# A change to a kernel

A Trainium2 kernel in Tile. Each change is traced through the code before it is run; then its result is given, and at the end why.

## The reference

~~~python
import math
import jax, jax.numpy as jnp
from jax import lax
import numpy as np
D_MODEL = 1024
BATCH = 1
SEQ = 1024
DEPTH = 2
BLOCK_Q = 128
EPS = 1e-6
MLA_HEADS = 6
MLA_Q_LORA = 384
MLA_KV_LORA = 256
MLA_NOPE = 64
MLA_ROPE = 32
MLA_V = 64
ROPE_THETA = 10000.0
DSA_HEADS = 5
DSA_DIM = 64
IDX_HEADS = 8
IDX_DIM = 64
DSA_TOPK = 256
SB_HEADS = 5
SB_DIM = 64
REL_BUCKETS = 32
REL_MAX_DIST = 128
D_FF = -(-8 * D_MODEL // (3 * 256)) * 256
PLE_DIM = 256
MIX_WIDTH = MLA_HEADS * MLA_V + DSA_HEADS * DSA_DIM + SB_HEADS * SB_DIM
IN_SPLITS = (MLA_Q_LORA, MLA_KV_LORA, MLA_ROPE,
             DSA_HEADS * DSA_DIM, DSA_DIM, DSA_DIM,
             IDX_HEADS * IDX_DIM, IDX_DIM, IDX_HEADS,
             SB_HEADS * SB_DIM, SB_HEADS * SB_DIM, SB_HEADS * SB_DIM)
D_IN = sum(IN_SPLITS)
kernel_name = "hybrid_mla_dsa_stickbreak_trunk"
def rms_norm(x, g):
    xf = x.astype(jnp.float32)
    y = xf * lax.rsqrt(jnp.mean(xf * xf, axis=-1, keepdims=True) + EPS)
    return (y * g.astype(jnp.float32)).astype(x.dtype)
def apply_rope(x, pos):
    half = x.shape[-1] // 2
    inv = ROPE_THETA ** (-jnp.arange(half, dtype=jnp.float32) / half)
    ang = pos.astype(jnp.float32)[:, None] * inv[None, :]
    cos = jnp.cos(ang)[None, :, None, :].astype(x.dtype)
    sin = jnp.sin(ang)[None, :, None, :].astype(x.dtype)
    x1, x2 = x[..., :half], x[..., half:]
    return jnp.concatenate([x1 * cos - x2 * sin, x1 * sin + x2 * cos], axis=-1)
def t5_bucket(dist):
    max_exact = REL_BUCKETS // 2
    d = jnp.maximum(dist, 1).astype(jnp.float32)
    large = max_exact + (jnp.log(d / max_exact) / math.log(REL_MAX_DIST / max_exact)
                         * (REL_BUCKETS - max_exact)).astype(jnp.int32)
    large = jnp.minimum(large, REL_BUCKETS - 1)
    return jnp.where(dist < max_exact, dist, large)
def mixer_block(q0, pos, mla_q, mla_k, mla_v, dsa_q, dsa_k, dsa_v,
                idx_q, idx_k, idx_w, sb_q, sb_k, sb_v, rel_bias, topk):
    B = mla_q.shape[0]
    sl = lambda a: lax.dynamic_slice_in_dim(a, q0, BLOCK_Q, axis=1)
    qpos = q0 + jnp.arange(BLOCK_Q, dtype=jnp.int32)
    causal = pos[None, :] <= qpos[:, None]
    strict = pos[None, :] < qpos[:, None]
    s = jnp.einsum('bqhd,bkhd->bhqk', sl(mla_q), mla_k).astype(jnp.float32) * (MLA_NOPE + MLA_ROPE) ** -0.5
    s = jnp.where(causal[None, None], s, -jnp.inf)
    pr = jax.nn.softmax(s, axis=-1).astype(mla_v.dtype)
    o_mla = jnp.einsum('bhqk,bkhd->bqhd', pr, mla_v).reshape(B, BLOCK_Q, MLA_HEADS * MLA_V)
    ilog = jnp.einsum('bqhd,bkd->bqhk', sl(idx_q), idx_k) * IDX_DIM ** -0.5
    isc = jnp.einsum('bqhk,bqh->bqk', jax.nn.relu(ilog), sl(idx_w)).astype(jnp.float32)
    isc = jnp.where(causal[None], isc, -jnp.inf)
    _, sel = lax.top_k(isc, topk)
    valid = sel <= qpos[None, :, None]
    gather = jax.vmap(lambda a, i: a[i])
    kg = gather(dsa_k, sel)
    vg = gather(dsa_v, sel)
    bias = rel_bias[t5_bucket(jnp.maximum(qpos[None, :, None] - sel, 0))]
    a = (jnp.einsum('bqhd,bqjd->bhqj', sl(dsa_q), kg).astype(jnp.float32) * DSA_DIM ** -0.5
         + jnp.transpose(bias, (0, 3, 1, 2)).astype(jnp.float32))
    a = jnp.where(valid[:, None], a, -jnp.inf)
    pa = jax.nn.softmax(a, axis=-1).astype(vg.dtype)
    o_dsa = jnp.einsum('bhqj,bqjd->bqhd', pa, vg).reshape(B, BLOCK_Q, DSA_HEADS * DSA_DIM)
    z = jnp.einsum('bqhd,bkhd->bhqk', sl(sb_q), sb_k).astype(jnp.float32) * SB_DIM ** -0.5
    m = strict[None, None]
    l1m = jnp.where(m, jax.nn.log_sigmoid(-z), 0.0)
    suffix = lax.cumsum(l1m, axis=3, reverse=True) - l1m
    w = jnp.where(m, jnp.exp(jax.nn.log_sigmoid(z) + suffix), 0.0).astype(sb_v.dtype)
    o_sb = jnp.einsum('bhqk,bkhd->bqhd', w, sb_v).reshape(B, BLOCK_Q, SB_HEADS * SB_DIM)
    return jnp.concatenate([o_mla, o_dsa, o_sb], axis=-1)
def setup_inputs(seed: int = 0) -> dict:
    key = jax.random.key(seed)
    ks = jax.random.split(key, 18)
    f32 = jnp.float32
    nrm = lambda k, shape, scale: jax.random.normal(k, shape, f32) * scale
    gain = lambda k, shape: 1.0 + 0.05 * jax.random.normal(k, shape, f32)
    return {
        "x": nrm(ks[0], (BATCH, SEQ, D_MODEL), 1.0),
        "p": nrm(ks[1], (DEPTH, BATCH, SEQ, PLE_DIM), 1.0),
        "w_in": nrm(ks[2], (DEPTH, D_MODEL, D_IN), D_MODEL ** -0.5),
        "attn_norm": gain(ks[3], (DEPTH, D_MODEL)),
        "mla_q_norm": gain(ks[4], (DEPTH, MLA_Q_LORA)),
        "mla_w_uq": nrm(ks[5], (DEPTH, MLA_Q_LORA, MLA_HEADS * (MLA_NOPE + MLA_ROPE)), MLA_Q_LORA ** -0.5),
        "mla_kv_norm": gain(ks[6], (DEPTH, MLA_KV_LORA)),
        "mla_w_ukv": nrm(ks[7], (DEPTH, MLA_KV_LORA, MLA_HEADS * (MLA_NOPE + MLA_V)), MLA_KV_LORA ** -0.5),
        "rel_bias": nrm(ks[8], (REL_BUCKETS, DSA_HEADS), 0.5),
        "w_o": nrm(ks[9], (DEPTH, MIX_WIDTH, D_MODEL), MIX_WIDTH ** -0.5),
        "ffn_norm": gain(ks[10], (DEPTH, D_MODEL)),
        "w_gate": nrm(ks[11], (DEPTH, D_MODEL, D_FF), D_MODEL ** -0.5),
        "w_up": nrm(ks[12], (DEPTH, D_MODEL, D_FF), D_MODEL ** -0.5),
        "w_down": nrm(ks[13], (DEPTH, D_FF, D_MODEL), D_FF ** -0.5),
        "ple_norm": gain(ks[14], (DEPTH, D_MODEL)),
        "w_ple_gate": nrm(ks[15], (DEPTH, D_MODEL, D_MODEL), D_MODEL ** -0.5),
        "w_ple_proj": nrm(ks[16], (DEPTH, PLE_DIM, D_MODEL), PLE_DIM ** -0.5),
        "final_norm": gain(ks[17], (D_MODEL,)),
    }
def reference(x, p, w_in, attn_norm, mla_q_norm, mla_w_uq, mla_kv_norm, mla_w_ukv,
              rel_bias, w_o, ffn_norm, w_gate, w_up, w_down, ple_norm, w_ple_gate,
              w_ple_proj, final_norm):
    B, S, _ = x.shape
    n_blk = S // BLOCK_Q
    topk = min(DSA_TOPK, S // 4)
    pos = jnp.arange(S, dtype=jnp.int32)
    offsets = [int(o) for o in np.cumsum(IN_SPLITS)[:-1]]
    starts = jnp.arange(n_blk, dtype=jnp.int32) * BLOCK_Q
    h = x
    for i in range(DEPTH):
        hn = rms_norm(h, attn_norm[i])
        proj = hn @ w_in[i]
        (c_q, c_kv, k_rope, dq, dk, dv, iq, ik, iw, sq, sk, sv) = jnp.split(proj, offsets, axis=-1)
        q = (rms_norm(c_q, mla_q_norm[i]) @ mla_w_uq[i]).reshape(B, S, MLA_HEADS, MLA_NOPE + MLA_ROPE)
        q = jnp.concatenate([q[..., :MLA_NOPE], apply_rope(q[..., MLA_NOPE:], pos)], axis=-1)
        kv = (rms_norm(c_kv, mla_kv_norm[i]) @ mla_w_ukv[i]).reshape(B, S, MLA_HEADS, MLA_NOPE + MLA_V)
        kr = apply_rope(k_rope[:, :, None, :], pos)
        mla_k = jnp.concatenate([kv[..., :MLA_NOPE],
                                 jnp.broadcast_to(kr, (B, S, MLA_HEADS, MLA_ROPE))], axis=-1)
        mla_v = kv[..., MLA_NOPE:]
        dsa_q = dq.reshape(B, S, DSA_HEADS, DSA_DIM)
        idx_q = iq.reshape(B, S, IDX_HEADS, IDX_DIM)
        idx_w = iw * IDX_HEADS ** -0.5
        sb_q = sq.reshape(B, S, SB_HEADS, SB_DIM)
        sb_k = sk.reshape(B, S, SB_HEADS, SB_DIM)
        sb_v = sv.reshape(B, S, SB_HEADS, SB_DIM)
        blocks = lax.map(lambda q0: mixer_block(q0, pos, q, mla_k, mla_v, dsa_q, dk, dv,
                                                idx_q, ik, idx_w, sb_q, sb_k, sb_v,
                                                rel_bias, topk), starts)
        mix = jnp.transpose(blocks, (1, 0, 2, 3)).reshape(B, S, MIX_WIDTH)
        h = h + mix @ w_o[i]
        hf = rms_norm(h, ffn_norm[i])
        h = h + (jax.nn.silu(hf @ w_gate[i]) * (hf @ w_up[i])) @ w_down[i]
        g = jax.nn.sigmoid(rms_norm(h, ple_norm[i]) @ w_ple_gate[i])
        h = h + g * (p[i] @ w_ple_proj[i])
    return rms_norm(h, final_norm)
_drawn_inputs = setup_inputs
def setup_inputs(seed=0):
    import zlib
    import numpy as np
    out = dict(_drawn_inputs(seed))
    spreads = {}
    factors = {'mla_q_norm': 8.0, 'mla_kv_norm': 6.962, 'ple_norm': 5.027}
    for name, (base, spread) in spreads.items():
        noise = np.random.default_rng([zlib.crc32(name.encode()), seed]).standard_normal(out[name].shape)
        drawn = base * np.exp(spread * noise) if base else spread * noise
        out[name] = __import__('jax').numpy.asarray(drawn.astype(out[name].dtype))
    for name, factor in factors.items():
        out[name] = (out[name] * factor).astype(out[name].dtype)
    return out
~~~

## The kernel

This version passes the check below. Parts that the changes do not touch are left out, as marked.

~~~python
import math
from contextlib import ExitStack, contextmanager
import concourse.bass as bass
import concourse.tile as tile
from concourse import mybir
from concourse._compat import with_exitstack
F32 = mybir.dt.float32
R = mybir.dt.float32r
BF = mybir.dt.bfloat16
I32 = mybir.dt.int32
AF = mybir.ActivationFunctionType
ALU = mybir.AluOpType
AX = mybir.AxisListType
T = 1024
D = 1024
DT = D // 128
NT = T // 128
DEPTH = 2
HALF = 512
# ... lines 20 to 30 left out
D_IN = 2664
FIRST = ((O_DQ + 256, O_DQ + 320), (O_IK, O_IK + 64))
MIX_ORDER = (6, 7, 0, 1, 2, 3, 4, 5)
TC_ARGS = {"schedule_with_timeline_sim": True}
MANUAL = {mybir.EngineType.PE}
TOPK_RATE = (1.1, 1.2)
BUBBLE = 6
NORM_LATER = 1
PTS, AS, VS = 2, 2, 2
WR, WH, WL, ACTS, TMPS, MIXS = 3, 2, 2, 26, 3, 2
FASTEST = 0.3
CUT = 3
PIECE = 256
VAL_AT = 6
STEP_W, STEPS = (4.0, 1.0), (220, 380)
SPARSE_W = 1.0
NORM_AT = (8, 5)
BIAS_AT = 60
DELAY, PAUSE = 24, 6
AHEAD, EVAC = -3000, -1000
LAG = (3, 3)
DENSE = {"in": 1188, "full": 2622, "last": 2028}
ATT = (256, 500, 356, 400)
TOPK_W = (51, 157)
def f32(ap):
    return ap.bitcast(F32)
def weave(main, side, main_total, side_total, finished, clock):
    credit, left, side_left = 0.0, float(main_total), float(side_total)
    for w in main:
        credit += w * min(side_left / max(left, 1.0), FASTEST)
        while credit > 0:
            v = next(side, -1)
            if v is None:
                credit = 0.0
            elif v < 0:
                side_left = credit = 0.0
            else:
                credit -= v
                side_left = max(side_left - v, 0.0)
        left -= w
    idle = 0
    while not finished():
        idle = idle + 1 if next(side, 0) is None else 0
        clock[0] += 10000 * (idle == 1)
        assert idle < 3
@with_exitstack
def trunk(ctx: ExitStack, tc, x, p, w_in, attn_norm, mla_q_norm, mla_w_uq, mla_kv_norm, mla_w_ukv,
          rel_bias, w_o, ffn_norm, w_gate, w_up, w_down, ple_norm, w_ple_gate, w_ple_proj, final_norm,
          rope, buckets, swap, out):
    nc = tc.nc
    PE, ACT, DVE, POOL = nc.tensor, nc.scalar, nc.vector, nc.gpsimd
    def pool(name, bufs=1, **kw):
        return ctx.enter_context(tc.tile_pool(name=name, bufs=bufs, **kw))
    const = pool("const")
    wp = pool("wp", 2)
    dp = pool("dp", 2)
# ... lines 87 to 93 stand in the diff
    def S_tile():
        return psS.tile([128, 2, HALF], F32, name="S")
    def T_tile():
        return psT.tile([128, HALF], F32, name="T")
    def D_tile():
        return psD.tile([128, HALF], F32, name="D")
    def act_tile(dt=R):
        return dp.tile([128, HALF], dt, name="act", bufs=ACTS)
    def h_tile():
        return dp.tile([128, HALF], F32, name="h", bufs=8)
    def spare_tile(m):
        if m < 6:
            return ap.tile([128, T], F32, name="P" if m < 4 else "A", bufs=4 if m < 4 else 2)[:, :HALF]
        if m == 6:
            return ap.tile([128, T], F32, name="kraw")[:, :HALF]
        return ap.tile([128, NT, 64], F32, name="vraw").rearrange("p t c -> p (t c)")
    def tmp_tile(dt=F32):
        return dp.tile([128, HALF], dt, name="tmp", bufs=TMPS)
    def stage_tile(dt=F32):
        return dp.tile([128, HALF], dt, name="stg", bufs=3)
    def rr_tile():
        return dp.tile([128, HALF], F32, name="rr", bufs=3)
    identF = const.tile([128, 128], F32, name="identF")
    POOL.memset(identF, 0.0)
    POOL.affine_select(identF, identF, pattern=[[-1, 128]], compare_op=ALU.not_equal, fill=1.0,
                       base=0, channel_multiplier=1)
    identB = const.tile([128, 128], BF, name="identB")
    DVE.tensor_copy(identB, identF)
    flipF = tmp_tile()[:, :128]
    POOL.memset(flipF, 0.0)
    POOL.affine_select(flipF, flipF, pattern=[[1, 128]], compare_op=ALU.not_equal, fill=1.0,
                       base=-127, channel_multiplier=1)
    flipR = const.tile([128, 128], R, name="flipR")
    DVE.tensor_copy(flipR, flipF)
    maskF = tmp_tile()[:, :128]
    POOL.memset(maskF, 0.0)
    POOL.affine_select(maskF, maskF, pattern=[[-1, 128]], compare_op=ALU.is_ge, fill=NEG,
                       base=0, channel_multiplier=1)
    maskC = const.tile([128, 128], BF, name="maskC")
    DVE.tensor_copy(maskC, maskF)
    maskS = const.tile([128, 128], BF, name="maskS")
    POOL.memset(maskS, 0.0)
    POOL.affine_select(maskS, maskS, pattern=[[-1, 128]], compare_op=ALU.is_gt, fill=NEG,
                       base=0, channel_multiplier=1)
    ones = const.tile([128, 1], F32, name="ones")
    DVE.memset(ones, 1.0)
    zeros = const.tile([128, 128], F32, name="zeros")
    DVE.memset(zeros, 0.0)
    s_q = const.tile([128, 1], F32, name="s_q")
    DVE.memset(s_q, 0.125)
    s_qk = const.tile([128, 1], F32, name="s_qk")
    DVE.memset(s_qk, 1.0)
    DVE.memset(s_qk[:64], 0.125)
    swp = const.tile([104, 128], F32, name="swp")
    def split_w(raw, hi, lo, *order):
        if order:
# ... lines 150 to 175 left out
    def load_x(half):
        xt = []
        for c in range(2):
            xt.append([])
            for t in range(4):
                r = slice((half * 4 + t) * 128, (half * 4 + t + 1) * 128)
                a = act_tile(F32)
                nc.sync.dma_start(a, x[0, r, c * HALF:(c + 1) * HALF])
                xt[c].append(a)
            if half == 0 and c == 0:
# ... lines 186 to 227 left out
        (px, wx, mx, done), (py, wy, my) = x, y()
# ... lines 229 to 243 left out
    class Norm:
        def __init__(self, n, gain=None, scale=1.0):
            self.n, self.gain, self.scale = n, gain, scale
            self.acc = self.sums = self.rep = None
            self.res, self.pending, self.i = [], [], 0
        def tile(self, src):
            d, self.i = self.i, self.i + 1
            late = self.i > self.n - 2
            if self.gain is not None:
                g = self.gain[:, d:d + 1]
                hi, lo = act_tile(), act_tile()
                with priority(AHEAD if late else EVAC):
                    ACT.activation(hi, src, AF.Copy, scale=g)
                    DVE.scalar_tensor_tensor(lo, src, g, f32(hi), op0=ALU.mult, op1=ALU.subtract)
                self.res.append((hi, lo))
            if self.sums is not None:
                return
            if d == 0:
                self.acc = rr_tile()
                ACT.activation(self.acc, src, AF.Square)
            else:
                with priority(AHEAD if late else 0):
                    sq = tmp_tile()
                    ACT.activation(sq, src, AF.Square)
                    (DVE if late else POOL).tensor_tensor(self.acc, self.acc, sq, op=ALU.add)
# ... lines 269 to 275 left out
        def rstd(self):
            if self.sums is not None:
                ps = self.sums
            else:
                ps = T_tile()
                for t in range(4):
                    PE.matmul(ps[:, t:t + 1], self.acc[:, t * 128:(t + 1) * 128], ones, start=True, stop=True)
            with priority(AHEAD):
# ... lines 284 to 289 left out
                for _ in range(3):
# ... lines 291 to 293 left out
                if self.scale != 1.0:
                    DVE.tensor_scalar(y, y, self.scale, None, op0=ALU.mult)
            return y
        def replicate(self, factor=None):
            ps = T_tile()
# ... lines 299 to 319 left out
    h_d = {i: scratch(f"h{i}", DT, 128, HALF) for i in range(2)}
    sc = {}
    for L in range(DEPTH):
        for i in range(2):
            k = (L, i)
            sc["iq", k] = [scratch(f"iq{L}{i}{j}", 128, HALF) for j in range(4)]
            sc["dq", k] = [scratch(f"dq{L}{i}{j}", 128, HALF) for j in range(3)]
            sc["dk", k] = scratch(f"dk{L}{i}", 64, HALF)
            sc["kr", k] = scratch(f"kr{L}{i}", 32, HALF)
            sc["sb", k] = [scratch(f"sb{L}{i}{j}", 128, HALF) for j in range(SB_H)]
            sc["v", k] = [scratch(f"v{L}{i}{j}", 128, 2, 4, 64) for j in range(3)]
            sc["mq", k] = [scratch(f"mq{L}{i}{j}", 128, HALF) for j in range(MLA_H)]
            sc["mk", k] = [scratch(f"mk{L}{i}{j}", 128, HALF) for j in range(3)]
            sc["mv", k] = [scratch(f"mv{L}{i}{j}", 128, 2, 4, 64) for j in range(3)]
            sc["mix", k] = [scratch(f"mix{L}{i}{j}", 128, HALF) for j in range(DT)]
# ... lines 335 to 337 left out
    def store(dst, src, *key):
        nc.sync.dma_start(dst, src)
        stored[key] = clock[0]
    def values(X, dst, *key):
        ps = T_tile()
# ... lines 343 to 346 left out
        store(dst, v.rearrange("p (h t c) -> p h t c", h=2, t=4), *key)
    def in_projection(L, half, norm, h):
        k = (L, half)
        hn = norm.res
        norm.start(*NORM_AT)
        for d in range(DT):
            nc.sync.dma_start(h_d[half][d], h[d])
        def weights(cols):
            return first_w.pop() if first_w else load_cols([w_in[L, :, a:b] for a, b in cols], DT)
        def evacuate(ps, X, scale=1.0, to=None, then=None):
            m = ps.shape[0]
            def f():
                with priority(EVAC):
                    DVE.scalar_tensor_tensor(X[:m], ps, scale, norm.rep[:m], op0=ALU.mult, op1=ALU.mult)
                if to is not None:
                    kind, j = to
                    store(sc[kind, k][j], X, kind, k, j)
                if then is not None:
                    then()
            norm.when(f)
        def proj(X, cols, *a):
            w = weights(cols)
            ps = D_tile()
# ... lines 370 to 372 left out
        def rotated_keys(X=X):
            ps = T_tile()
            PE.matmul(ps, swp, X[:104], start=True, stop=True)
            cs = tmp_tile()
            nc.sync.dma_start(cs, rope[:, half * HALF:(half + 1) * HALF])
# ... lines 378 to 381 left out
            store(sc["kr", k], kr[64:96], "kr", k)
        def index_weights(X=X):
            ps = T_tile()
# ... lines 385 to 389 left out
        def then(X=X):
            store(sc["dk", k], X[:64], "dk", k)
            after(4, index_weights)
            after(8, rotated_keys)
        px, wx = D_tile(), weights(FIRST)
        py, wy = D_tile()[:104], weights(((O_DK, O_DK + 64), (O_KR, O_KR + 32), (O_IW, O_IW + 8)))
# ... lines 396 to 418 left out
        nq.start(6, 16, rope[:, half * HALF:(half + 1) * HALF])
        for j in range(2):
            yield from proj(stage_tile(), [(O_DQ + 128 * j, O_DQ + 128 * j + 128)], s_q, ("dq", j))
        for j in range(3):
            w = load_cols([mla_w_ukv[L, :, 256 * j:256 * j + 256]], 2, lambda t: t.rearrange(
                "p (i g c) -> p g i c", i=2, g=2), lambda t: t.rearrange("p (g i c) -> p g i c", g=2, i=2))
            for i, kind in enumerate(("mk", "mv")):
                ps = D_tile()
# ... lines 427 to 430 left out
                if kind == "mk":
                    store(sc["mk", k][j], X, "mk", k, j)
                else:
                    after(VAL_AT, lambda X=X, j=j: values(X, sc["mv", k][j], "mv", k, j))
        for hh in range(MLA_H):
# ... lines 436 to 439 left out
            ps = D_tile()
# ... lines 441 to 444 left out
            store(sc["mq", k][hh], X, "mq", k, hh)
        tick(99)
    def layer_rest(L, half):
        k = (L, half)
        mix = {}
        final = L == DEPTH - 1 and half == 1
        for i, j in enumerate(MIX_ORDER):
            if i >= 4:
                a = tmp_tile()
            elif final:
                if i % 2 == 0:
                    pair = ap.tile([128, 2, HALF], F32, name="PT", bufs=PTS)
# ... lines 457 to 465 left out
        norm = Norm(DT, gains["ffn", L])
        def weights(m):
            return load_cols([w_o[L, :, m * 128:(m + 1) * 128]], DT)
        def add(m, ps):
            hm = spare_tile(m) if final else h_tile()
            nc.sync.dma_start(hm, h_d[half][m])
# ... lines 472 to 474 left out
            norm.tile(hm)
        px, wx, py = D_tile(), weights(0), D_tile()
        yield from gemm_pair((px, wx, 0, lambda: add(0, px)), lambda: (py, weights(1), 0), mix, MIX_ORDER, CUT)
        add(1, py)
        for m in range(2, DT):
            w, ps = weights(m), D_tile()
            yield from gemm(ps, w, mix, MIX_ORDER)
            add(m, ps)
        ffn, norm = norm, Norm(DT, gains["ple", L])
# ... lines 484 to 486 left out
        def embedding(pr, j):
            ps = T_tile()
# ... lines 489 to 493 left out
        def down(fs, act):
            def add(m, ps):
                with priority(EVAC):
                    DVE.tensor_add(h[m], h[m], ps)
                if fs[-1] == FT - 1:
                    norm.tile(h[m])
            def weights(m):
                return load_cols([w_down[L, fs[0] * 128:(fs[-1] + 1) * 128, m * 128:(m + 2) * 128]], len(fs))
            w, px, py = weights(0), D_tile(), D_tile()
# ... lines 503 to 505 left out
            for m in range(2, DT):
                if m % 2 == 0:
                    w = weights(m)
                ps = D_tile()
                yield from gemm(ps, w, act, range(len(fs)), m0=(m % 2) * 128)
                add(m, ps)
        for g0 in range(0, FT, FG):
            fs = range(g0, min(g0 + FG, FT))
            act = []
            if fs[-1] == FT - 1:
                pr = wp.tile([128, 4, PLE], F32, name="wr", bufs=WR)
                nc.sync.dma_start(pr, p[L, 0, half * HALF:(half + 1) * HALF].rearrange("(t p) c -> p t c", p=128))
            for f in fs:
# ... lines 519 to 522 left out
                pg = D_tile()
                G, t = tmp_tile(), tmp_tile()
                def gate(pg=pg, G=G, t=t):
                    with priority(EVAC):
                        DVE.tensor_mul(G, pg, ffn.rep)
                        ACT.activation(t, G, AF.Tanh, scale=0.5)
                        DVE.scalar_tensor_tensor(t, t, 1.0, G, op0=ALU.add, op1=ALU.mult)
                        POOL.tensor_tensor(t, t, ffn.rep, op=ALU.mult)
                pu = D_tile()
# ... lines 532 to 550 left out
        ple, last = norm, L == DEPTH - 1
        norm = Norm(DT, None if last else gains["attn", L + 1])
        ple.start(*NORM_AT)
        yield BUBBLE
        def embed(m, g):
            nonlocal wj
            if m % 2 == 0:
                raw = stage_tile()
                nc.sync.dma_start(raw.rearrange("p (k c) -> p k c", k=2),
                                  w_ple_proj[L, :, m * 128:(m + 2) * 128].rearrange("(k p) c -> p k c", p=128))
                wj = split_w(raw, stage_tile(R), stage_tile(R))
            ps = D_tile()
            yield from gemm(ps, [w.rearrange("p (k c) -> p k c", k=2) for w in wj], pT, range(2), m0=(m % 2) * 128)
            with priority(EVAC):
                DVE.scalar_tensor_tensor(g, g, 1.0, ps, op0=ALU.add, op1=ALU.mult)
                DVE.scalar_tensor_tensor(h[m], g, 0.5, h[m], op0=ALU.mult, op1=ALU.add)
            norm.tile(h[m])
            if last:
                ACT.activation(h[m], h[m], AF.Copy, scale=gains["final"][:, m:m + 1])
        wj = None
        gates = []
        def gate(pg):
            g = tmp_tile()
            gates.append(g)
            def f():
                with priority(EVAC):
                    DVE.tensor_mul(g, pg, ple.rep)
                    ACT.activation(g, g, AF.Tanh, scale=0.5)
            ple.when(f)
        def weights(m):
            return load_cols([w_ple_gate[L, :, m * 128:(m + 1) * 128]], DT)
        px, wx, py, wy = D_tile(), weights(0), D_tile(), weights(1)
        yield from gemm_pair((px, wx, 0, lambda: gate(px)), lambda: (py, wy, 0), ple.res, range(DT), CUT)
        gate(py)
        yield from embed(0, gates[0])
        for m in range(2, DT):
            w, pg = weights(m), D_tile()
            yield from gemm(pg, w, ple.res, range(DT))
            gate(pg)
            yield from embed(m - 1, gates[m - 1])
        yield from embed(DT - 1, gates[DT - 1])
        if not last:
            yield from in_projection(L + 1, half, norm, h)
            return
        def piece(t, c, tile):
            ps = tile()
            for d in range(4):
                PE.transpose(ps[:, d * 128:(d + 1) * 128], h[c * 4 + d][:, t * 128:(t + 1) * 128], identF)
            o = act_tile(F32)
            if c:
                ACT.activation(o, ps, AF.Copy, scale=norm.r[:, t:t + 1])
            else:
                DVE.tensor_scalar(o, ps, norm.r[:, t:t + 1], None, op0=ALU.mult)
            tt = half * 4 + t
            nc.sync.dma_start(out[0, tt * 128:(tt + 1) * 128, c * HALF:(c + 1) * HALF], o)
        if half == 0:
            after(4, norm.rstd)
            for i in range(8):
# ... lines 609 to 616 stand in the diff
        k = (L, half)
        nk = HALF * (half + 1)
        tiles = [4 * half + i for i in range(4)]
        itiles = [t for t in tiles if t >= 2]
        off, o = {}, 0
        for t in itiles:
# ... lines 623 to 628 stand in the diff
            t = clock[0]
            while clock[0] - t < PAUSE:
                yield None
        def halves(kind, *j):
            return [(kind, (L, i), *j) for i in range(half + 1)]
        def fetch_k(srcs):
            raw = ap.tile([128, T], F32, name="kraw")
            for i in range(half + 1):
                for r0, s in srcs((L, i)):
                    nc.sync.dma_start(raw[r0:r0 + s.shape[0], i * HALF:(i + 1) * HALF], s)
            def f():
                kh, kl = ap.tile([128, T], R, name="kh"), ap.tile([128, T], R, name="kl")
                split(raw[:, :nk], kh[:, :nk], kl[:, :nk])
                return kh, kl
            return f
        def fetch_q(src):
            raw = ap.tile([128, HALF], F32, name="qraw")
            nc.sync.dma_start(raw[:64], src)
            nc.sync.dma_start(raw[64:], src)
            def f():
                qs = ap.tile([128, HALF], R, name="qh", bufs=2)
                ACT.copy(qs, raw)
                DVE.tensor_sub(qs[64:], raw[64:], f32(qs[64:]))
                return qs
            return f
        def fetch_v(kind, j, i2):
            raw = ap.tile([128, NT, 64], F32, name="vraw")
            n = 4 * (half + 1)
            for i in range(half + 1):
                nc.sync.dma_start(raw[:, 4 * i:4 * i + 4, :], sc[kind, (L, i)][j][:, i2])
            def f():
                V = ap.tile([128, NT, 128], R, name="V", bufs=VS)
                split(raw[:, :n], V[:, :n, :64], V[:, :n, 64:])
                return V
            return f
        def scores(t, qs, ks, extra=None):
            n = 128 * (t + 1)
# ... lines 666 to 672 stand in the diff
                    mms[1:1] = extra(t, S[:, i], n - i * w)
                for j, (o, a, b) in enumerate(mms):
                    PE.matmul(o, a, b, start=j == 0, stop=j == len(mms) - 1)
            if np_ == 1:
                return S[:, 0, :n], lambda a: a[:, :n], AX.X
            return S[:, :, :w], lambda a: a[:, :n].rearrange("p (a w) -> p a w", a=2), AX.XY
        def masked(mask):
            return lambda t, S, e: [(S[:, e - 128:e], identB, mask)]
        def P_tiles(name, bufs):
            if half:
                while True:
                    yield ap.tile([128, T], F32, name=name, bufs=bufs)
            a = ap.tile([128, 2, HALF], F32, name=name, bufs=bufs)
            yield a[:, 0]
            yield a[:, 1]
        class Chunk:
            def __init__(self, head, c, mix, row):
                self.head, self.c, self.mix, self.row = head, c, mix, row
                self.n = c + 1
                self.P, self.S, self.pt = [], [None, None], {}
            def scores(self, q):
                self.S[q] = scores(2 * self.c + q, *self.head.qk())
            def column(self, jp, jj):
                return 256 * (1 - jj if jp == self.c else jj)
            def piece(self, jp):
                ps = self.ps = T_tile()
                for jj in range(2):
                    for q in range(2):
                        j, t, o = 2 * jp + jj, 2 * self.c + q, self.column(jp, jj) + q * 128
                        if j <= t:
                            PE.transpose(ps[:, o:o + 128], self.P[q][:, j * 128:(j + 1) * 128], identF)
            def post_piece(self, jp):
                pt = self.pt[jp] = ap.tile([128, 2, HALF], R, name="PT", bufs=PTS)
                o = 128 if jp == self.c else 0
                if o:
                    ACT.copy(pt[:, :, :o], zeros.unsqueeze(1).to_broadcast([128, 2, o]))
                ACT.copy(pt[:, 0, o:], self.ps[:, o:])
                DVE.tensor_sub(pt[:, 1, o:], self.ps[:, o:], f32(pt[:, 0, o:]))
            def pv(self, jp):
                if jp == 0:
                    self.O = psO.tile([128, HALF], F32, name="O")
                pt = self.pt.pop(jp)
                for jj in range(2):
                    j, o = 2 * jp + jj, self.column(jp, jj)
                    for s in range(2):
                        PE.matmul(self.O[:, :256], self.head.V[:, j, :], pt[:, s, o:o + 256],
                                  start=j == 0 and s == 0, stop=j == 2 * self.n - 1 and s == 1)
            def out(self):
                return self.mix()[self.row:self.row + 64, (self.c % 2) * 256:(self.c % 2) * 256 + 256]
            def finish(self):
                o = sm.tile([64, 256], F32, name="o", bufs=2)
                ACT.copy(o, self.O[64:128, :256])
                DVE.tensor_add(self.out(), self.O[:64, :256], o)
        class Softmax(Chunk):
            def post_scores(self, q):
                t = 2 * self.c + q
                S, view, axis = self.S[q]
                if q == 0:
                    self.rs = self.head.sums()[:, 2 * (self.c % 2):2 * (self.c % 2) + 2]
                    self.tiles = P_tiles("P", 4)
                P = next(self.tiles)
                nm = sm.tile([128, 2], F32, name="nm")
                am = self.head.addmask
                if am is None or t < 2:
                    DVE.tensor_reduce(nm[:, 0:1], S, axis=axis, op=ALU.max, negate=True)
                    src = S
                else:
                    DVE.tensor_tensor_reduce(view(P), S, view(am(t)), 1.0, NEG, op0=ALU.add,
                                             op1=ALU.max, accum_out=nm[:, 1:2])
                    DVE.tensor_scalar(nm[:, 0:1], nm[:, 1:2], -1.0, None, op0=ALU.mult)
                    src = view(P)
                ACT.activation(view(P), src, AF.Exp, bias=nm[:, 0:1], accum_out=self.rs[:, q:q + 1])
                if q == 1:
                    DVE.reciprocal(self.rs, self.rs)
                self.P.append(P)
        class Stick(Chunk):
            def post_scores(self, q):
                S, view, _ = self.S[q]
                n = 128 * (2 * self.c + q + 1)
                if q == 0:
                    self.tiles, self.atiles = P_tiles("P", 4), P_tiles("A", 2)
                P, A = next(self.tiles), next(self.atiles)
                ACT.activation(view(A), S, AF.Sigmoid, scale=-1.0)
                ACT.activation(view(P), S, AF.Sigmoid)
                DVE.tensor_tensor_scan(A[:, :n][:, ::-1], A[:, :n][:, ::-1],
                                       zeros[:, 0:1].to_broadcast([128, n]),
                                       initial=1.0, op0=ALU.mult, op1=ALU.add)
                POOL.tensor_tensor(P[:, :n - 1], P[:, :n - 1], A[:, 1:n], op=ALU.mult)
                self.P.append(P)
        mixes, rows = {}, {}
        def mix_of(i):
            def f():
                j = i // 2
                if j not in mixes:
                    mixes[j] = ap.tile([128, HALF], F32, name="mix", bufs=MIXS)
                return mixes[j]
            return f, (i % 2) * 64
        class Head:
            addmask = v = None
            def __init__(self, kind, i, done):
                self.kind, self.i, self.done = kind, i, done
                mix, row = mix_of(i)
                self.chunks = [kind.chunk(self, c, mix, row) for c in (2 * half, 2 * half + 1)]
            def fetch_values(self):
                if self.v is not None:
                    self.fv = fetch_v(*self.v)
            def split_values(self):
                if self.v is not None:
                    self.V = self.fv()
                elif self.i > MLA_H:
                    self.V = heads[heads.index(self) - 1].V
            def sums(self):
                j = self.i // 2
                if j not in rows:
                    rows[j] = sm.tile([128, 2, 4], F32, name="rows")
                return rows[j][:, self.i % 2]
            def norm(self):
# ... lines 790 to 796 stand in the diff
                    for t in range(4):
                        PE.transpose(self.S[:n, t * 128:(t + 1) * 128],
                                     wide[:, t, :n // 64].rearrange("p h c -> p (h c)"), identF)
            def scale(self):
                if self.done and self.i // 2 in rows:
                    m = mixes[self.i // 2][:self.n]
                    DVE.tensor_mul(m, m, self.S[:self.n])
            def store(self):
                if self.done:
                    store(sc["mix", k][self.i // 2], mixes[self.i // 2], "mix", k, self.i // 2)
        class StickHead(Head):
            chunk = Stick
            def needs(self):
                j = self.i - MLA_H - DSA_H
                return halves("sb", j) + halves("v", (j + 1) // 2)
            def fetch(self):
                j = self.i - MLA_H - DSA_H
                self.v = "v", (j + 1) // 2, (j + 1) % 2
                self.f = (fetch_q(sc["sb", k][j][:64]),
                          fetch_k(lambda kk: [(0, sc["sb", kk][j][64:]), (64, sc["sb", kk][j][64:])]))
            def split(self):
                self.q, self.k = (f() for f in self.f)
            def qk(self):
                return (self.q, self.q), self.k, masked(maskS)
        class LatentHead(Head):
            chunk = Softmax
            def needs(self):
                i = self.i
                return [("mq", k, i)] + halves("mk", i // 2) + halves("kr") + halves("mv", i // 2)
            def fetch(self):
                i, r = self.i, (self.i % 2) * 64
                self.raw = ap.tile([128, HALF], F32, name="qraw")
                nc.sync.dma_start(self.raw, sc["mq", k][i])
                self.v = "mv", i // 2, i % 2
                self.f = fetch_k(lambda kk: [(0, sc["mk", kk][i // 2][r:r + 64]), (64, sc["kr", kk]),
                                             (96, sc["kr", kk])])
            def split(self):
                qh = ap.tile([128, HALF], R, name="qh", bufs=2)
                ql = ap.tile([128, HALF], R, name="ql")
                split(self.raw, qh, ql)
                kh, kl = self.f()
                self.q, self.k = (qh, qh, ql), (kh, kl, kh)
            def qk(self):
                return self.q, self.k, masked(maskC)
        class SparseHead(Head):
            chunk = Softmax
            def addmask(self, t):
                return isc[:, off[t]:off[t] + 128 * (t + 1)]
            def needs(self):
                return [("dq", k, j) for j in range(3)] + halves("dk") + halves("v", 0)
            def fetch(self):
                j = self.i - MLA_H
                r = (j % 2) * 64
                if j == 0:
                    self.v = "v", 0, 0
                    SparseHead.f = fetch_k(lambda kk: [(0, sc["dk", kk]), (64, sc["dk", kk])])
                self.fq = fetch_q(sc["dq", k][j // 2][r:r + 64])
# ... lines 854 to 862 left out
            def bias(self, t, S, e):
                if t == 0:
                    return [(S[:, :128], flipR, self.tb[:, s, 128:]) for s in range(2)]
                return [(S[:, e - 256:e], flipR, self.tb[:, s, :]) for s in range(2)]
            def qk(self):
                return (self.q, self.q), self.k, self.bias
        def indexer():
# ... lines 870 to 874 left out
            def accumulate(hh, t, S, view):
                n = 128 * (t + 1)
                rl = ap.tile([128, T], F32, name="P", bufs=4)
                ACT.activation(view(rl), S, AF.Relu)
# ... lines 879 to 893 left out
            for hh in range(IDX_H):
# ... lines 895 to 897 left out
                for i, t in enumerate(itiles):
                    S, view, _ = scores(t, (qs, qs), (kh, kl))
                    accumulate(hh, t, S, view)
# ... lines 901 to 903 left out
        def topk():
# ... lines 905 to 908 left out
            junk = ap.tile([128, T], mybir.dt.uint8, name="junk")
            def count(c, op):
                for i, t in enumerate(itiles):
                    n = 128 * (t + 1)
                    DVE.tensor_scalar(junk[:, :n], isc[:, off[t]:off[t] + n], c[:, i:i + 1], None,
                                      op0=op, op1=ALU.add, accum_out=cnt[:, i:i + 1])
                    yield 0.13 + n / 960
            DVE.memset(cand, 0)
            yield from count(cand.bitcast(F32), ALU.is_ge)
            DVE.tensor_scalar(inc, cnt, float(TOPK), None, op0=ALU.is_ge)
            DVE.tensor_scalar(inc, inc, -1.0, None, op0=ALU.mult)
            DVE.tensor_scalar(xm, inc, -1, None, op0=ALU.bitwise_xor)
            DVE.tensor_scalar(cand, xm, 1 << 30, None, op0=ALU.bitwise_xor)
            for b in range(30, -1, -1):
                yield from count(cand.bitcast(F32), ALU.is_ge)
                DVE.tensor_scalar(inc, cnt, float(TOPK), float(1 << b), op0=ALU.is_lt, op1=ALU.mult)
                DVE.scalar_tensor_tensor(cand, inc, (1 << b) >> 1, cand, op0=ALU.bitwise_xor, op1=ALU.bitwise_xor)
                yield 0.2
            thr = cand.bitcast(F32)
            yield from count(thr, ALU.is_gt)
            DVE.tensor_scalar(cnt, cnt, -1.0, float(TOPK), op0=ALU.mult, op1=ALU.add)
            for i, t in enumerate(itiles):
                n = 128 * (t + 1)
                s = isc[:, off[t]:off[t] + n]
                c = slice(i, i + 1)
                eq, cum = (ap.tile([128, T], F32, name="A", bufs=AS) for _ in range(2))
                DVE.tensor_scalar(eq[:, :n], s, thr[:, c], None, op0=ALU.is_equal)
                DVE.tensor_tensor_scan(cum[:, :n], ones.to_broadcast([128, n]), eq[:, :n], initial=0.0,
                                       op0=ALU.mult, op1=ALU.add)
                yield 2.5 * n / 960
                DVE.scalar_tensor_tensor(eq[:, :n], cum[:, :n], cnt[:, c], eq[:, :n], op0=ALU.is_le, op1=ALU.mult)
                DVE.scalar_tensor_tensor(eq[:, :n], s, thr[:, c], eq[:, :n], op0=ALU.is_gt, op1=ALU.add)
                DVE.tensor_scalar(s, eq[:, :n], -NEG, NEG, op0=ALU.mult, op1=ALU.add)
                yield 2.5 * n / 960
        yield from indexer()
        heads = [StickHead(StickHead, MLA_H + DSA_H + j, j % 2 == 0 and j > 0) for j in range(SB_H)]
        heads += [LatentHead(LatentHead, j, j % 2 == 1) for j in range(MLA_H)]
        heads += [SparseHead(SparseHead, MLA_H + j, j % 2 == 1 or j == DSA_H - 1) for j in range(DSA_H)]
        post, prod = {}, {}
        def at(d, step, f, *a):
            d.setdefault(step, []).append((f, a))
        load, first_sparse, nb = {}, None, 3 + 4 * half
        s0 = LAG[half] + 2
        for hd in heads:
            for ci, ch in enumerate(hd.chunks):
                lag = LAG[half]
                if ci == 0:
                    at(load, s0 - lag - 2, hd.fetch)
                    at(load, s0 - lag - 1, hd.split)
                    at(load, s0 - 3, hd.fetch_values)
                    at(load, s0 - 1, hd.split_values)
                    if hd.kind is SparseHead and first_sparse is None:
                        first_sparse = s0 - lag + 1
                for q in range(2):
                    at(prod, s0 - lag + q, ch.scores, q)
                    at(post, s0 - lag + q + 1, ch.post_scores, q)
# ... lines 965 to 985 stand in the diff
                while f.__name__ == "fetch" and not have(*f.__self__.needs()):
                    yield None
                f(*a)
            if step + 1 == first_sparse:
                for _ in background:
                    pass
            for f, a in sorted(post.get(step + 1, []), key=lambda fa: order[fa[0].__name__]):
                f(*a)
            credit += tk * (TOPK_RATE[0] if step < SB_H * nb else TOPK_RATE[1])
            last = next((i for i in reversed(nc.cur_bb.bb.instructions) if i.engine == DVE.engine), None)
            with tc.issue_after(last):
                while credit > 0:
                    credit -= next(background, 1e9)
            yield weights[step] * unit
    def to_features(xt, half):
        h = []
        norm = Norm(DT, gains["attn", 0])
        norm.tokens(xt)
        for d in range(DT):
            ps = D_tile()
            for t in range(4):
                PE.transpose(ps[:, t * 128:(t + 1) * 128], xt[d // 4][t][:, (d % 4) * 128:(d % 4 + 1) * 128], identF)
            if d == 0 and half == 0:
                pg = T_tile()
                PE.transpose(pg[:, :GR], gtmp[:GR, :128], identF[:GR, :GR])
                DVE.tensor_copy(gall, pg[:, :GR])
            hd = h_tile()
            if half and d % 2:
                ACT.copy(hd, ps)
            else:
                DVE.tensor_copy(hd, ps)
            h.append(hd)
            norm.tile(hd)
        return norm, h
    nc.sync.dma_start(swp, swap[:104])
    ctx.enter_context(tc.manual_schedule(engines=MANUAL))
    begin = to_features(xt, 0)
    def relative_bias():
        bk = act_tile(F32)
        nc.sync.dma_start(bk[:33, :384], buckets)
        rb = const.tile([33, DSA_H], F32, name="rb")
        DVE.memset(rb[32:33], NEG)
        nc.sync.dma_start(rb[:32], rel_bias)
        ps = T_tile()
        PE.matmul(ps[:DSA_H, :384], rb, bk[:33, :384], start=True, stop=True)
        bv = tmp_tile()
        DVE.tensor_copy(bv[:DSA_H, :384], ps[:DSA_H, :384])
        nc.sync.dma_start(tb_d, bv[:DSA_H, :384])
    def first():
        after(BIAS_AT, relative_bias)
        yield from in_projection(0, 0, *begin)
        second = to_features(load_x(1), 1)
        yield from in_projection(0, 1, *second)
    ended = []
    def heads_of_all():
        for L in range(DEPTH):
            for half in range(2):
                yield from attention(L, half)
                ended.append((L, half))
# ... lines 1045 to 1048 left out
    for _ in layer_rest(1, 1):
# ... lines 1050 to 1053 left out
def _constants():
    import numpy as np
    half = 16
    inv = np.float32(10000.0) ** (-np.arange(half, dtype=np.float32) / np.float32(half))
# ... lines 1058 to 1096 left out
~~~

## The check

Each version is built for the chip and then run in the instruction-level simulator with its race detector on. The run must end, and the outputs must be finite and agree with the reference within bounds. A version can fail by a data race, a semaphore race, a deadlock, NaN or inf, wrong values, a read of memory that it has not written, or a refusal by the build. The simulator fills memory that was never written with NaN and refuses most reads of bytes that still belong to an earlier tile. Tile gives a tile its slot at its first write; tiles of one tag take their slots in the order in which the code first writes them, while other ready work may be reordered; a deadlock over slots is found when the kernel is built. The race detector takes semaphore waits and drains, with what follows from them, as order. Queue order serves between TensorE's matmuls and transposes, except in the row-tile case below; on another engine it does not order a compute instruction's write after an earlier compute instruction's read, whatever the distance. It also counts as data races, when nothing orders them, two engines on one PSUM bank and 32-partition quadrant, reads included; two matmuls from different row tiles of one tiling mode into one bank and quadrant; and two Pool instructions in which different Q7 cores both read or both write the same 16 partitions, the cores being counted from each operand's start partition. A wait on an engine's compute instruction covers its earlier compute instructions. Most reads of SBUF or PSUM bytes last written under another tensor's name are refused, padding included.

## Change 1, to the kernel above

~~~diff
--- before.py
+++ after.py
@@ -87,7 +87,7 @@
     ap = pool("ap", 1)
     sm = pool("sm", 4)
     PS = bass.MemoryType.PSUM
-    psS, psT, psO, psD = pool("psS", 2, space=PS), pool("psT", 1, space=PS), pool("psO", 1, space=PS), pool("psD", 2, space=PS)
+    psS, psT, psO, psD = pool("psS", 1, space=PS), pool("psT", 2, space=PS), pool("psO", 1, space=PS), pool("psD", 3, space=PS)
     dram = pool("dram", 1, space=bass.MemoryType.DRAM)
     def scratch(name, *shape):
         return dram.tile(list(shape), F32, name=name)
@@ -609,8 +609,8 @@
                 after(12 + 2 * i, lambda i=i: piece(i % 4, i // 4, T_tile))
             return
         norm.rstd()
-        tiles = [S_tile()[:, i] for _ in range(2) for i in range(2)]
-        tiles += [T_tile(), psO.tile([128, HALF], F32, name="O"), D_tile(), D_tile()]
+        S = S_tile()
+        tiles = [S[:, 0], S[:, 1], T_tile(), T_tile(), psO.tile([128, HALF], F32, name="O"), D_tile(), D_tile(), D_tile()]
         for i in range(8):
             piece(i % 4, i // 4, lambda: tiles[i])
     def attention(L, half):
@@ -623,6 +623,13 @@
             off[t] = o
             o += 128 * (t + 1)
         isc = ap.tile([128, 3328], F32, name="isc")
+        if half == 0:
+            own, uses = S_tile(), [0]
+        def S_banks():
+            if half:
+                return S_tile()
+            uses[0] += 1
+            return own[:, uses[0] % 2:uses[0] % 2 + 1]
         def have(*keys):
             return all(clock[0] - stored.get(key, 1e9) >= DELAY for key in keys)
         def pause():
@@ -666,7 +673,7 @@
             w = max(n, 256)
             np_, w = (1, w) if w <= 512 else (2, w // 2)
             ql = (t % 4) * 128
-            S = S_tile()
+            S = S_banks()
             for i in range(np_):
                 mms = [(S[:, i, :w], a[:, ql:ql + 128], b[:, i * w:i * w + w]) for a, b in zip(qs, ks)]
                 if i == np_ - 1 and extra is not None:
@@ -790,7 +797,7 @@
                 j = self.i // 2
                 if self.done and j in rows:
                     self.n = n = 64 if self.i % 2 == 0 else 128
-                    self.S = S_tile()[:, 0]
+                    self.S = T_tile()
                     wide = sm.tile([128, 4, 2, 64], F32, name="wide", bufs=1)
                     ACT.copy(wide[:, :, :n // 64], rows[j].rearrange("p h t -> p t h")[:, :, :n // 64].unsqueeze(
                         3).to_broadcast([128, 4, n // 64, 64]))
@@ -965,21 +972,21 @@
                 for jp in range(ch.n):
                     at(prod, s0 + jp, ch.piece, jp)
                     at(post, s0 + jp + 1, ch.post_piece, jp)
-                    at(prod, s0 + jp + 1, ch.pv, jp)
-                at(post, s0 + ch.n + 1, ch.finish)
+                    at(prod, s0 + jp + 2, ch.pv, jp)
+                at(post, s0 + ch.n + 2, ch.finish)
                 if ci == 1:
-                    at(prod, s0 + ch.n + NORM_LATER - 1, hd.norm)
-                    at(post, s0 + ch.n + NORM_LATER, hd.scale)
-                    at(post, s0 + ch.n + NORM_LATER, hd.store)
+                    at(prod, s0 + ch.n + NORM_LATER, hd.norm)
+                    at(post, s0 + ch.n + NORM_LATER + 1, hd.scale)
+                    at(post, s0 + ch.n + NORM_LATER + 1, hd.store)
                 s0 += ch.n
         order = {"finish": 0, "scale": 1, "store": 2, "post_piece": 3, "post_scores": 4, "pv": 5, "norm": 6, "piece": 7,
                  "scores": 8}
         background = topk()
         tk = TOPK_W[half] / max(first_sparse - 1, 1)
         credit = 0.0
-        weights = [(STEP_W[0] + STEP_W[1] * len(prod.get(step, []))) * (1.0 if step < first_sparse else SPARSE_W) for step in range(s0 + 4)]
+        weights = [(STEP_W[0] + STEP_W[1] * len(prod.get(step, []))) * (1.0 if step < first_sparse else SPARSE_W) for step in range(s0 + 5)]
         unit = STEPS[half] / sum(weights)
-        for step in range(s0 + 4):
+        for step in range(s0 + 5):
             for f, a in sorted(prod.get(step, []), key=lambda fa: order[fa[0].__name__]):
                 f(*a)
             for f, a in load.get(step, []):
~~~

### Trace

1. The diff, hunk by hunk.
   - PSUM pools: `psS` 2→1, `psT` 1→2, `psD` 2→3; `psO` stays at 1.
   - Final pieces: one S tile split in two, two T, one O, three D.
   - `attention`: new `own`, `uses`, `S_banks`.
   - `scores` takes its tile from `S_banks()`.
   - `Head.norm` takes `T_tile()` instead of half an S tile.
   - Schedule: `pv`, `finish`, `norm`, `scale`, `store` each one step later; the loop and `weights` run to `s0 + 5`.

2. Banks. S is `[128, 2, HALF]` fp32, 4096 bytes per partition, so 2 banks; T, O and D are 2048 bytes, 1 bank each. Sum: 1·2 + 2 + 1 + 3 = 8. The Trainium skill's PSUM page gives 8 banks per partition, so the pools fit exactly.

3. When things run inside a step. The loop runs `prod[step]`, then loads, then `post[step + 1]`. `scores(q)` is registered in prod at `s0 - lag + q` and `post_scores(q)` in post at `s0 - lag + q + 1`, so both execute in the same step, scores first.

4. Can two score results be alive in one step? Half 1: chunks c = 2, 3 with n = 3, 4. With s0 = 5 and lag 3, chunk 2 scores in steps 2, 3; s0 becomes 8 and chunk 3 scores in 5, 6; s0 becomes 12 and the next head scores in 9, 10. There is never more than one, so one S slot serves: each tile is read before the next is written in code order.
   Half 0: c = 0, 1 with n = 1, 2. Chunk 0 scores in steps 2, 3; chunk 1 (s0 = 6) in 3, 4; the next head (s0 = 8) in 5, 6. Step 3 has two scores, both written before either post. A single S tile per call would be stuck here, so `own` has to cover it.

5. `own` in half 0. `uses[0] % 2` alternates, and the two scores in step 3 are consecutive calls, so they take different banks. The slice `own[:, b:b+1]` is `[128, 1, 512]`. In half 0, t ≤ 3, n ≤ 512, so `np_` is 1 and `S[:, 0, :w]` is in range; the `np_ == 2` return is never reached. `start=j == 0` clears only that bank's bits, so the other bank's accumulation is untouched. A later write to a bank after its readers is a dependency within one tile, which Tile tracks and waits on.

6. Does another S tile get requested while `own` lives? The printed callers of `S_tile` are the final pieces (after all attention), `S_banks` in half 1 and `own` itself; `Head.norm` no longer asks. The halves are run one after another by `heads_of_all`, so `own`'s last read precedes half 1's first S write. In half 1 `own` is unbound, but `S_banks` returns before touching it. Some stretches are left out; nothing printed shows another user. The indexer's `scores` is followed at once by `accumulate`, so it also needs one buffer.

7. T with two slots. One piece runs per step, since the chunks' piece ranges tile the steps, and `norm` adds a second T in the step after the next head's first. Order 6 then 7 writes norm's T and then piece's T; `scale` and `post_piece` read both in that same step. Two live tiles, two slots.
   Question: the `yield None` during a fetch wait lets dense code request a third T between write and read. Would that lock? `scale` needs `finish` (fed by `pv`, earlier on PE) and norm's transposes, also earlier. `post_piece` needs the transposes and a PT slot whose `pv` was earlier. Neither needs any later PE instruction, so both are ready work and can free the slots ahead of the dense write.

8. PT with `PTS` = 2 and the later `pv`. `post_piece(jp)` writes in step s0+jp; `pv(jp)` reads in step s0+jp+2. In step s, prod first consumes the PT of step s−2, then post writes the PT of step s. Live afterwards: those of s−1 and s. Two slots suffice on first, middle and last trips, across chunks too, because pieces stay one per step. `self.pt` holds both keys until `pop`.

9. O with one slot. Chunk of n pieces: O is first written in step s0+2, last in s0+n+1; `finish` is post s0+n+2, thus step s0+n+1, after that `pv`. The next chunk's first `pv` is in step s0+n+2. For n = 1: write and finish in s0+2, next in s0+3. No overlap.

10. V with `VS` = 2. Let E be the next head's s0. A head's last `pv` is now in step E+1. The head after next splits V in step E+N−1 at the load phase, N = 3 or 7. With N = 3 that is E+2, after E+1. The margin is one step, and it is enough.

11. Mix with `MIXS` = 2. Mix 5 (head 11) stays until head 10, so the others share one slot. Head 13's `store` runs in step E+1; head 14's first `finish`, which allocates mix 7, is in step E+n+1 ≥ E+2. The same spacing holds for 7→0 and later pairs. Within step E+1 the order is `finish`, `scale`, `store`, so the mix is complete before scaling and before the DMA.

12. Norm operands. `rows[j]` had its reciprocal in `post_scores`, several steps earlier; `rows` has 4 buffers. `self.S[:n, t*128:...]` spans 512 columns of a one-bank T. DVE's `tensor_mul` has one PSUM input, the other in SBUF, which is legal.

13. Loop end. The last `finish`, `scale`, `store` run in step s0+1 with the final s0; the range reaches s0+4 and `weights` has s0+5 entries, so nothing is dropped or indexed past the end.

14. Final pieces. Eight pieces take S bank 0, S bank 1, T, T, O, D, D, D: each its own bank, with counts equal to the pool sizes. PE writing S bank 1 while DVE reads bank 0 is on different banks, which the skill's collision rule allows. `rstd`'s T is written earlier and is consumed in forming `norm.r`, so its slot frees.

15. Weighing. No access was found unordered, no slot count too small, no bank shared across engines without a tile dependency. The riskiest new access is the half-0 step with two score groups in `own`; `return own[:, uses[0] % 2:uses[0] % 2 + 1]` closes it by giving consecutive calls different banks. Next is V's one-step margin. The forecast is that the version passes, with the left-out lines as the remaining doubt.

Verdict before the run: it passes the check (chance of passing: 84 in 100).

### Result

The version passed the check. It also gave the right result on a Trainium2 chip.

## Why change 1 passed

A near version produced NaN or inf:

~~~text
NonfiniteError: dt.float32@h_4844_set:[[512, 128], [1, 512]]_acted has 16256 nonfinite elements, 24.8046875%
~~~

From that version to this one:

~~~diff
--- before.py
+++ after.py
@@ -798,5 +798,5 @@
                 if self.done and j in rows:
                     self.n = n = 64 if self.i % 2 == 0 else 128
-                    self.S = S_banks()[:, 0]
+                    self.S = T_tile()
                     wide = sm.tile([128, 4, 2, 64], F32, name="wide", bufs=1)
                     ACT.copy(wide[:, :, :n // 64], rows[j].rearrange("p h t -> p t h")[:, :, :n // 64].unsqueeze(
~~~

The easiest place to break is the half-0 step that holds `norm` and two `scores`. With E the next head's s0, `norm` runs in step E+1. So do the head after next's chunk 0 with q = 1 and its chunk 1 with q = 0. `order` puts `norm` (6) before `scores` (8), and `scale` comes only in that step's post phase.

The near version's `self.S = S_banks()[:, 0]` made three calls on the two banks of `own`. The third call, t = 2 with 384 columns, returned to `norm`'s bank and replaced the replicated reciprocals before `DVE.tensor_mul(m, m, self.S[:self.n])` read them. Tile keeps that order, so the fault is wrong data, not a race.

The message fits. The causal mask hits every column but the first of the diagonal block at columns 256 to 383, and `w_o` likely spreads each bad token over all 128 features: 127 · 128 = 16256, and 127 of 512 is 24.8046875%. How `NEG` turns nonfinite is likely overflow; its value is not printed.

`self.S = T_tile()` leaves only the two scores on `own`. In step E+1 it shares `psT` with one `piece`, two tiles in two slots. The rule comes from the code: two alternating banks hold two unread results.

The trace in hindsight. The forecast was right. Steps 4 and 5 decided it, by counting two half-0 scores alive and giving them different banks; step 6 noted that `Head.norm` had left S, and step 7 counted `norm` plus one piece on two T slots.

Step 4's "would be stuck" is a guess: it was not run, and step 7's own argument about ready readers would apply there too. Step 6 rested on left-out lines for other users of S. Step 6 did not set `norm` beside the two scores in step E+1, where a third user of `own` would matter.

The pass settles for the checker the doubts about slots of T, V and mix; the chip result was right as well.

To carry over. When successive calls alternate between the two banks of one PSUM tile, list every caller in each schedule step and check that no third call comes before the first result is read. Dependency tracking keeps such an overwrite ordered, but does not make it right.
